# A change to a kernel

A Trainium2 kernel in Tile. Each change is traced through the code before it is run; then its result is given, and at the end why.

## The inputs

From the reference program:

~~~python
D_MODEL = 1024
BATCH = 1
SEQ = 2048
DEPTH = 1
CTX_LEN = 256
GRID_W = 64
N_MIXERS = 4
BRANCH_W = D_MODEL // 2
MIX_W = N_MIXERS * BRANCH_W
HEAD_DIM = 64
N_HEADS_A = BRANCH_W // HEAD_DIM
A_CONV = 4
RG_C = 8.0
B_CONV = 3
C_CONV = 31
POOL_WINDOWS = (2, 4, 8, 16)
POOL_GROUP = BRANCH_W // len(POOL_WINDOWS)
N_IN_SLOTS = 11
IN_W = N_IN_SLOTS * BRANCH_W
RMS_EPS = 1e-6
LN_EPS = 1e-5
kernel_name = "hybrid_parallel_group_flow_backbone"
_drawn_inputs = setup_inputs
def setup_inputs(seed: int = 0) -> dict:
    key = jax.random.key(seed)
    ks = jax.random.split(key, 26)
    f32 = jnp.float32
    nrm = lambda k, shape, s: jax.random.normal(k, shape, f32) * s
    u = jax.random.uniform(ks[12], (DEPTH, 2, BRANCH_W), f32, minval=0.9, maxval=0.999)
    pa = u ** (1.0 / RG_C)
    a_lam = jnp.log(pa) - jnp.log1p(-pa)
    return {
        "x": nrm(ks[0], (BATCH, SEQ, D_MODEL), 1.0),
        "c": nrm(ks[1], (BATCH, D_MODEL), 1.0),
        "ctx": nrm(ks[2], (BATCH, CTX_LEN, D_MODEL), 1.0),
        "c_ctx": nrm(ks[3], (D_MODEL,), 1.0),
        "mod_w": nrm(ks[4], (DEPTH, D_MODEL, 3 * D_MODEL), 0.5 * D_MODEL ** -0.5),
        "mod_b": nrm(ks[5], (DEPTH, 3 * D_MODEL), 0.02),
        "norm_g": 1.0 + nrm(ks[6], (DEPTH, D_MODEL), 0.05),
        "w_in": nrm(ks[7], (DEPTH, D_MODEL, IN_W), D_MODEL ** -0.5),
        "w_out": nrm(ks[8], (DEPTH, MIX_W, D_MODEL), MIX_W ** -0.5),
        "a_conv": nrm(ks[9], (DEPTH, 2, A_CONV, BRANCH_W), A_CONV ** -0.5),
        "a_wr": nrm(ks[10], (DEPTH, 2, N_HEADS_A, HEAD_DIM, HEAD_DIM), HEAD_DIM ** -0.5),
        "a_br": nrm(ks[11], (DEPTH, 2, BRANCH_W), 0.1),
        "a_wi": nrm(ks[13], (DEPTH, 2, N_HEADS_A, HEAD_DIM, HEAD_DIM), HEAD_DIM ** -0.5),
        "a_bi": nrm(ks[14], (DEPTH, 2, BRANCH_W), 0.1),
        "a_lam": a_lam,
        "b_conv": nrm(ks[15], (DEPTH, B_CONV, BRANCH_W), B_CONV ** -0.5),
        "c_conv": nrm(ks[16], (DEPTH, C_CONV, BRANCH_W), C_CONV ** -0.5),
        "c_ln_g": 1.0 + nrm(ks[17], (DEPTH, BRANCH_W), 0.05),
        "c_ln_b": nrm(ks[18], (DEPTH, BRANCH_W), 0.02),
        "c_pw": nrm(ks[19], (DEPTH, BRANCH_W, BRANCH_W), BRANCH_W ** -0.5),
        "c_pw_b": nrm(ks[20], (DEPTH, BRANCH_W), 0.02),
        "d_w": nrm(ks[21], (DEPTH, len(POOL_WINDOWS), POOL_GROUP, POOL_GROUP), POOL_GROUP ** -0.5),
        "d_b": nrm(ks[22], (DEPTH, len(POOL_WINDOWS), POOL_GROUP), 0.02),
        "d_scale": 1.0 + nrm(ks[23], (DEPTH, BRANCH_W), 0.1),
        "final_g": 1.0 + nrm(ks[24], (D_MODEL,), 0.05),
    }
def setup_inputs(seed=0):
    import zlib
    import numpy as np
    out = dict(_drawn_inputs(seed))
    spreads = {}
    factors = {'ctx': 200.0,
     'a_br': 8.0,
     'a_bi': 5.6,
     'c_ln_g': 22.802,
     'c_ln_b': 55.519,
     'c_pw_b': 41.663,
     'd_b': 8.0,
     'd_scale': 6.321,
     'c_ctx': 2.73}
    for name, (base, spread) in spreads.items():
        noise = np.random.default_rng([zlib.crc32(name.encode()), seed]).standard_normal(out[name].shape)
        drawn = base * np.exp(spread * noise) if base else spread * noise
        out[name] = __import__('jax').numpy.asarray(drawn.astype(out[name].dtype))
    for name, factor in factors.items():
        out[name] = (out[name] * factor).astype(out[name].dtype)
    return out
~~~

## The kernel

This version passes the check below.

~~~python
from contextlib import ExitStack
import concourse.bass as bass
import concourse.tile as tile
from concourse import mybir
from concourse.masks import make_identity
from concourse._compat import with_exitstack
F32 = mybir.dt.float32
F32R = mybir.dt.float32r
AF = mybir.ActivationFunctionType
ALU = mybir.AluOpType
MUL, ADD, SUB = ALU.mult, ALU.add, ALU.subtract
P = 128
T = 2048
D = 1024
TC = 256
W = 512
NK = D // P
NQ = W // P
NB = T // 512
GW = 64
GR = T // GW
WINS = (2, 4, 8, 16)
RG_C = 8.0
RMS_EPS = 1e-6
LN_EPS = 1e-5
R_C, R_CK, R_MODB, R_NG, R_ACONV, R_BR, R_BI, R_LAM, R_BCONV, R_CCONV = 0, 2, 4, 10, 12, 20, 22, 24, 26, 29
R_LNG, R_LNB, R_PWB, R_DB, R_DSC, R_ALL = 60, 61, 62, 63, 64, 65
R_EARLY = 12
URGENT = 1000000
JOBS = (
    "X0 Y0 c0 G6 B0 G1 G5 A0 D1 b0 G3 G0 C1 B1 A1 G7 G2 C2 c1 c2 G4 A2 C3 b1 B2 D0 D2 c3 A3 d0 D3 B3 a0 "
    "F2 d1 F0 a1 b2 F3 F1 a2 b3 d2"
)
VA, ZA, BB, BC, BV, ZB, CA, CG, ZC, DV, ZD = range(11)
@with_exitstack
def flow_backbone_kernel(
    ctx: ExitStack, tc: tile.TileContext, x, c, ctx_in, c_ctx, mod_w, mod_b, norm_g, w_in, w_out,
    a_conv, a_wr, a_br, a_wi, a_bi, a_lam, b_conv, c_conv, c_ln_g, c_ln_b, c_pw, c_pw_b,
    d_w, d_b, d_scale, final_g, inv_cnt, out,
):
    nc = tc.nc
    PSUM = bass.MemoryType.PSUM
    const = ctx.enter_context(tc.tile_pool(name="const", bufs=1))
    big = ctx.enter_context(tc.tile_pool(name="big", bufs=4))
    mid = ctx.enter_context(tc.tile_pool(name="mid", bufs=3))
    wst_p = ctx.enter_context(tc.tile_pool(name="wst", bufs=2))
    wp = ctx.enter_context(tc.tile_pool(name="wp", bufs=3))
    lru_p = ctx.enter_context(tc.tile_pool(name="lru", bufs=4))
    acc_p = ctx.enter_context(tc.tile_pool(name="acc", bufs=1))
    zp = ctx.enter_context(tc.tile_pool(name="zp", bufs=3))
    bp = ctx.enter_context(tc.tile_pool(name="bp", bufs=2))
    sm = ctx.enter_context(tc.tile_pool(name="sm", bufs=2))
    dram = ctx.enter_context(tc.tile_pool(name="dram", bufs=1, space=bass.MemoryType.DRAM))
    pm = ctx.enter_context(tc.tile_pool(name="pm", bufs=4, space=PSUM))
    pa = ctx.enter_context(tc.tile_pool(name="pa", bufs=2, space=PSUM))
    pg = ctx.enter_context(tc.tile_pool(name="pg", bufs=2, space=PSUM))
    def l4(name, dt=F32, shape=(P, 1024)):
        return lru_p.tile(list(shape), dt, tag="l4", name=name)
    def z2(name, shape=(P, 512)):
        return zp.tile(list(shape), F32, tag="z2", name=name)
    def b2(name):
        return bp.tile([P, 512], F32, tag="b2", name=name)
    def mid_t(name, shape, dt=F32):
        return mid.tile(list(shape), dt, tag="mid", name=name)
    def main_ps(name):
        return pm.tile([P, 512], F32, tag="pm", name=name)
    def aux_ps(name):
        return pa.tile([P, 512], F32, tag="pa", name=name)
    def gate_ps(name):
        return pg.tile([P, 512], F32, tag="pg", name=name)
    def follow(later, earlier, reason):
        dep = mybir.DependencyInfo(mybir.DependencyClass.NoSync, mybir.DependencyReason.DATA)
        tc.add_manual_dep(later.ins, earlier.ins.name, dep, reason=reason)
    def split(hi, lo, src, sub=None):
        nc.scalar.activation(hi, src, AF.Copy)
        (sub or nc.vector).tensor_tensor(lo, src, hi.bitcast(F32), op=SUB)
    rows1 = z2("rows1", shape=(R_EARLY, W))
    for eng, r, n, src in (
        (nc.scalar, R_C, 2, c.rearrange("b (h w) -> (b h) w", w=W)),
        (nc.scalar, R_CK, 2, c_ctx.rearrange("(h w) -> h w", w=W)),
        (nc.gpsimd, R_MODB, 6, mod_b.rearrange("l (h w) -> (l h) w", w=W)),
        (nc.gpsimd, R_NG, 2, norm_g.rearrange("l (h w) -> (l h) w", w=W)),
    ):
        with tc.high_priority(offset=3 * URGENT):
            eng.dma_start(rows1[r : r + n, :], src)
    modw_t = [big.tile([P, NK, D], F32, tag="big", name=f"modw{part}") for part in range(2)]
    def load_modw(kk):
        for part in (1, 0):
            e = part * D + 256 * kk
            nc.sync.dma_start(
                modw_t[part][:, :, 256 * kk : 256 * kk + 256],
                mod_w[0, :, e : e + 256].rearrange("(k p) e -> p k e", p=P),
            )
    xs = [[l4(f"xt{i}") for i in range(4)]]
    def load_x(b):
        for i in range(4):
            nc.sync.dma_start(xs[b][i], x[0, (4 * b + i) * P : (4 * b + i + 1) * P, :])
    with tc.high_priority(offset=2 * URGENT):
        load_modw(0)
        load_x(0)
        for kk in range(1, 4):
            load_modw(kk)
    ident = const.tile([P, P], F32, name="ident")
    with tc.high_priority(offset=3 * URGENT):
        make_identity(nc, ident)
    onesm = const.tile([P, P], F32R, name="onesm")
    nc.scalar.activation(onesm, ident, AF.Copy, bias=1.0 / W, scale=0.0)
    fixed = const.tile([P, 4], F32, name="fixed")
    ones2, eps_rms, eps_ln = fixed[:, 0:2], fixed[:, 2:3], fixed[:, 3:4]
    for t, v in ((ones2, 1.0), (eps_rms, RMS_EPS), (eps_ln, LN_EPS)):
        nc.vector.memset(t, v)
    pt = const.tile([P, NQ, R_ALL], F32, name="pt")
    def par(r, q):
        return pt[:, q, r : r + 1]
    def transpose_rows(rows, r0, n):
        ps = aux_ps("pps")
        for q in range(NQ):
            nc.tensor.transpose(ps[:, q * P : q * P + n], rows[:, q * P : (q + 1) * P], ident[:n, :n])
        nc.vector.tensor_copy(pt[:, :, r0 : r0 + n], ps.rearrange("p (q n) -> p q n", n=P)[:, :, :n])
    with tc.high_priority(offset=3 * URGENT):
        transpose_rows(rows1, 0, R_EARLY)
    sc = const.tile([P, NK, 2], F32, name="sc")
    schl = const.tile([P, NK, 4], F32R, name="schl")
    pick = const.tile([4, 2], F32, name="pick")
    nc.vector.tensor_tensor(pick, ident[:4, 0:2], ident[:4, 2:4], op=ADD)
    modw_hl = big.tile([P, 2, 2, NK, 256], F32R, tag="big", name="modwhl")
    gk = const.tile([P, NK], F32, name="gk")
    mb = const.tile([P, 24], F32, name="mb")
    with tc.high_priority(offset=3 * URGENT):
        for w in range(2):
            r = R_C + 2 * w
            nc.scalar.activation(sc[:, :, w].rearrange("p (h q) -> p q h", q=NQ), pt[:, :, r : r + 2], AF.Silu)
        split(schl[:, :, 0:2], schl[:, :, 2:4], sc)
    nc.vector.tensor_copy(gk.rearrange("p (h q) -> p q h", q=NQ), pt[:, :, R_NG : R_NG + 2])
    nc.vector.tensor_copy(mb.rearrange("p (h q) -> p q h", q=NQ), pt[:, :, R_MODB : R_MODB + 6])
    mod = const.tile([P, 3, NK, 2], F32, name="mod")
    smul = const.tile([P, NK, 2], F32, name="smul")
    def mod_products(which, w, acc):
        nc.vector.tensor_scalar(acc, w(0), sc[:, 0, which : which + 1], None, op0=MUL)
        for k in range(1, NK):
            nc.vector.scalar_tensor_tensor(acc, w(k), sc[:, k, which : which + 1], acc, op0=MUL, op1=ADD)
    def mod_sums(part, e0, n, which, acc):
        ps = aux_ps("modps")
        for e in range(n):
            nc.tensor.matmul(ps[:, 2 * e : 2 * e + 2], lhsT=acc[:, e * P : (e + 1) * P], rhs=ones2, start=True, stop=True)
        m = part * NK + e0
        nc.vector.tensor_tensor(mod[:, part, e0 : e0 + n, which], ps[:, : 2 * n : 2], mb[:, m : m + n], op=ADD)
    def mod_scale(s, which):
        return nc.vector.scalar_tensor_tensor(smul[:, s, which], mod[:, 1, s, which], 1.0, gk[:, s], op0=ADD, op1=MUL)
    mod_end = [None]
    def modulation_pair(kk):
        cols = slice(256 * kk, 256 * kk + 256)
        ps = aux_ps("modps")[:4, :]
        for part in (1, 0):
            for h in range(2):
                ks = slice(4 * h, 4 * h + 4)
                hi, lo = (modw_hl[:, part, i, ks] for i in range(2))
                split(hi, lo, modw_t[part][:, ks, cols])
                for n, t in enumerate((hi, lo)):
                    for k in range(4):
                        nc.tensor.matmul(
                            ps[:, 256 * part : 256 * part + 256], lhsT=schl[:, 4 * h + k, :], rhs=t[:, k, :],
                            start=(h == 0 and n == 0 and k == 0), stop=(h == 1 and n == 1 and k == 3),
                        )
        row = b2("modrow")[:4, :]
        nc.vector.tensor_copy(row, ps)
        pt2 = aux_ps("modpt")
        for e in range(4):
            nc.tensor.matmul(pt2[:, 2 * e : 2 * e + 2], lhsT=row[:, e * P : (e + 1) * P], rhs=pick, start=True, stop=True)
        e0 = 2 * kk
        for part in (1, 0):
            nc.vector.tensor_tensor(
                mod[:, part, e0 : e0 + 2], pt2[:, 4 * part : 4 * part + 4].rearrange("p (k w) -> p k w", w=2),
                mb[:, part * NK + e0 : part * NK + e0 + 2].unsqueeze(2).broadcast_to([P, 2, 2]), op=ADD,
            )
        for w in range(2):
            mod_end[0] = mod_scale(slice(2 * kk, 2 * kk + 2), w)
    def mod_tile(part, e, which, acc, ws):
        n = NK // len(ws)
        for i, t in enumerate(ws):
            r, col = i * n * P, part * D + e * P
            nc.sync.dma_start(t, mod_w[0, r : r + n * P, col : col + P].rearrange("(k p) e -> p k e", p=P))
        mod_products(which, lambda k: ws[k // n][:, k % n, :], acc)
    def prepare(xs, which, dst, junk, first=None):
        n = len(xs)
        ss = sm.tile([P, 2, 4], F32, tag="ss", name="ss")
        rs = sm.tile([P, 4], F32, tag="rs", name="rs")
        for i in range(n):
            for u in range(2):
                half = xs[i][:, 512 * u : 512 * (u + 1)]
                if first is None and u == 1:
                    nc.vector.scalar_tensor_tensor(junk(i, u), half, 1.0, half, op0=MUL, op1=MUL, accum_out=ss[:, u, i : i + 1])
                else:
                    nc.scalar.activation(junk(i, u), half, AF.Square, accum_out=ss[:, u, i : i + 1])
        ss = ss[:, 0, :], ss[:, 1, :]
        nc.vector.tensor_tensor(ss[0][:, :n], ss[0][:, :n], ss[1][:, :n], op=ADD)
        ss = ss[0]
        nc.scalar.activation(rs[:, :n], ss[:, :n], AF.Sqrt, bias=eps_rms, scale=1.0 / D)
        nc.vector.reciprocal(rs[:, :n], rs[:, :n])
        for i in range(n):
            scaled = nc.vector.tensor_scalar(xs[i], xs[i], rs[:, i : i + 1], None, op0=MUL)
            if first is None:
                follow(scaled, mod_end[0], "the modulation goes first")
        m = n * P
        for kk in range(NK // 2):
            if first is not None:
                with tc.high_priority(offset=URGENT):
                    first(kk)
            hi, lo = dst(kk)
            for u in range(2):
                k = 2 * kk + u
                hf = z2("hf")[:, :m]
                ps = gate_ps("xps") if u == 1 or first is not None else aux_ps("xps")
                src = ps[:, :m]
                for i in range(n):
                    nc.tensor.transpose(ps[:, i * P : (i + 1) * P], xs[i][:, k * P : (k + 1) * P], ident)
                if u == 0 and first is None:
                    nc.vector.tensor_scalar(
                        hf, src, smul[:, k, which : which + 1], mod[:, 0, k, which : which + 1], op0=MUL, op1=ADD
                    )
                else:
                    nc.scalar.activation(
                        hf, src, AF.Identity, bias=mod[:, 0, k, which : which + 1], scale=smul[:, k, which : which + 1]
                    )
                split(hi[:, u], lo[:, u], hf)
    hb = []
    def prepare_block(b, xs, first=None):
        t = big.tile([P, NK, 2, 512], F32R, tag="big", name=f"hb{b}")
        prepare(
            xs, 0, lambda kk: (t[:, 2 * kk : 2 * kk + 2, 0, :], t[:, 2 * kk : 2 * kk + 2, 1, :]),
            lambda i, u: t[:, 2 * i + u, u, :] if b > 0 else gate_ps("xsq"), first,
        )
        hb.append(t)
    def load_w(slot, q, spare=False, sub=None):
        col = slot * W + q * P
        res = []
        with tc.high_priority(offset=URGENT):
            for hf in range(2):
                ws = wst_p.tile([P, 4, P], F32, tag="wst", name="ws")
                r = hf * 512
                nc.sync.dma_start(ws, w_in[0, r : r + 512, col : col + P].rearrange("(k p) e -> p k e", p=P))
                if spare and hf == 1:
                    both = acc_p.tile([P, 2, 4, P], F32R, tag="acc", name="whl")
                    wh, wl = both[:, 0], both[:, 1]
                else:
                    wh = wp.tile([P, 4, P], F32R, tag="wh", name="wh")
                    wl = wp.tile([P, 4, P], F32R, tag="wl", name="wl")
                split(wh, wl, ws, sub)
                res.append((wh, wl))
        return res
    def passes(w, k):
        wh, wl = w[k // 4]
        return ((wh[:, k % 4, :], 0), (wh[:, k % 4, :], 1), (wl[:, k % 4, :], 0))
    def project(slot, q, evac):
        w = load_w(slot, q)
        for pr in range(2):
            ps = [main_ps(f"ps{slot}_{q}_{2 * pr + u}") for u in range(2)]
            for k in range(NK):
                for n, (wk, part) in enumerate(passes(w, k)):
                    for u in range(2):
                        nc.tensor.matmul(
                            ps[u], lhsT=wk, rhs=hb[2 * pr + u][:, k, part, :],
                            start=(k == 0 and n == 0), stop=(k == NK - 1 and n == 2),
                        )
            with tc.high_priority(offset=URGENT):
                for u in range(2):
                    evac(2 * pr + u, ps[u])
    def project_two(jobs, before=lambda b: None):
        ws = [load_w(slot, q, j == 1, nc.gpsimd if len(hb) == 1 else None) for j, (slot, q, _) in enumerate(jobs)]
        for b in range(NB):
            before(b)
            for j, (slot, q, evac) in enumerate(jobs):
                ps = main_ps(f"ps{slot}_{q}_{b}")
                for k in range(NK):
                    for n, (wk, part) in enumerate(passes(ws[j], k)):
                        nc.tensor.matmul(
                            ps, lhsT=wk, rhs=hb[b][:, k, part, :],
                            start=(k == 0 and n == 0), stop=(k == NK - 1 and n == 2),
                        )
                with tc.high_priority(offset=URGENT):
                    evac(b, ps)
    st = const.tile([P, NQ, 2], F32, name="st")
    def gate_weights(q):
        gw = bp.tile([P, 4, P], F32, tag="b2", name="gw")
        nc.gpsimd.memset(gw, 0.0)
        for g, src in enumerate((a_wr, a_wi)):
            for hh in range(2):
                s = slice(hh * 64, hh * 64 + 64)
                nc.sync.dma_start(
                    gw[s, :, s].rearrange("p (n g) o -> p n g o", g=2)[:, :, g, :],
                    src[0, :, 2 * q + hh].rearrange("n i o -> i n o"),
                )
        return gw
    def split_gate_weights(q):
        gh = sm.tile([P, 4, P], F32R, tag="gwh", name="gwh", bufs=1)
        gl = sm.tile([P, 4, P], F32R, tag="gwl", name="gwl", bufs=1)
        split(gh, gl, gate_weights(q))
        return gh, gl
    last_act = [None]
    def lru_block(v, base, n, q, d, gw, init, tile4):
        w0 = R_ACONV + 4 * d
        o = base if d == 0 else base + 3
        xc = tile4("xc")
        nc.vector.tensor_scalar(xc, v[:, o : o + n], par(w0, q), None, op0=MUL)
        for k in range(1, 4):
            nc.vector.scalar_tensor_tensor(xc, v[:, o + k : o + k + n], par(w0 + k, q), xc, op0=MUL, op1=ADD)
        if n == TC:
            terms = ((gw, xc),)
        else:
            xh, xl = tile4("xh", F32R), tile4("xl", F32R)
            split(xh, xl, xc)
            terms = ((gw[0], xh), (gw[0], xl), (gw[1], xh))
        sig = []
        for g, bias in ((1, R_BI + d), (0, R_BR + d)):
            pss = []
            for u in range(0, n, 512):
                m = min(512, n - u)
                ps = gate_ps("gps")[:, :m]
                for i, (w, xx) in enumerate(terms):
                    nc.tensor.matmul(
                        ps, lhsT=w[:, 2 * d + g, :], rhs=xx[:, u : u + m], start=(i == 0), stop=(i == len(terms) - 1)
                    )
                pss.append((u, m, ps))
            dst = tile4("gate")
            for u, m, ps in pss:
                nc.scalar.activation(dst[:, u : u + m], ps, AF.Sigmoid, bias=par(bias, q))
            sig.append(dst)
        ig, r = sig
        a = tile4("a")
        nc.scalar.activation(a, r, AF.Exp, scale=nsp8[:, q, d : d + 1])
        nc.scalar.activation(r, r, AF.Tanh, scale=sp8[:, q, d : d + 1])
        nc.vector.tensor_tensor(ig, ig, xc, op=MUL)
        nc.scalar.activation(xc, a, AF.Square)
        nc.vector.scalar_tensor_tensor(xc, xc, 1.0, r, op0=ADD, op1=MUL)
        last_act[0] = nc.scalar.activation(xc, xc, AF.Sqrt)
        nc.vector.tensor_tensor(ig, ig, xc, op=MUL)
        if d == 0:
            nc.vector.tensor_tensor_scan(xc, a, ig, init, op0=MUL, op1=ADD)
        else:
            nc.vector.tensor_tensor_scan(xc[:, ::-1], a[:, ::-1], ig[:, ::-1], init, op0=MUL, op1=ADD)
        return xc
    def dram_t(name):
        return [dram.tile([P, 1024], F32, name=f"{name}_{pr}", tag=f"{name}_{pr}") for pr in range(2)]
    y_d = {(g, q): dram_t(f"y{g}{q}") for g in "abcd" for q in range(NQ)}
    dv_d = [dram_t(f"dv{q}") for q in range(NQ)]
    u_d = [dram_t(f"u{q}") for q in range(NQ)]
    cat_d = [dram.tile([P, 4, 16, P], F32, name=f"cat{b}", tag=f"cat{b}") for b in range(NB)]
    def to_cat(b, ch, y):
        nc.gpsimd.dma_start(cat_d[b][:, :, ch, :], y.rearrange("p (i t) -> p i t", t=P))
    def gated(g, q):
        ch = 4 * "abcd".index(g) + q
        def one(b, ps):
            sz = z2("sz")
            nc.scalar.activation(sz, ps, AF.Silu)
            if g == "c":
                nc.gpsimd.dma_start(y_d[g, q][b // 2][:, 512 * (b % 2) : 512 * (b % 2 + 1)], sz)
                return
            yt = z2("yt")
            nc.sync.dma_start(yt, y_d[g, q][b // 2][:, 512 * (b % 2) : 512 * (b % 2 + 1)])
            nc.vector.tensor_tensor(sz, sz, yt, op=MUL)
            to_cat(b, ch, sz)
        return one
    def c_slots(q):
        v = mid_t("vc", (P, T + 30))
        nc.gpsimd.memset(v[:, 0:15], 0.0)
        nc.gpsimd.memset(v[:, T + 15 : T + 30], 0.0)
        def ev_g(b, ps):
            nc.scalar.activation(v[:, 15 + 512 * b : 15 + 512 * (b + 1)], ps, AF.Sigmoid)
        def ev_a(b, ps):
            s = v[:, 15 + 512 * b : 15 + 512 * (b + 1)]
            nc.vector.tensor_tensor(s, ps, s, op=MUL)
        return v, ev_g, ev_a
    def c_conv31(v, q):
        for pr in range(2):
            o = 1024 * pr
            acc = acc_p.tile([P, 1024], F32, tag="acc", name="cacc")
            nc.vector.tensor_scalar(acc, v[:, o : o + 1024], par(R_CCONV, q), None, op0=MUL)
            for k in range(1, 31):
                nc.vector.scalar_tensor_tensor(acc, v[:, o + k : o + k + 1024], par(R_CCONV + k, q), acc, op0=MUL, op1=ADD)
            nc.gpsimd.dma_start(u_d[q][pr], acc)
    def group_c(q):
        v, ev_g, ev_a = c_slots(q)
        project(CG, q, ev_g)
        project(CA, q, ev_a)
        c_conv31(v, q)
    with tc.high_priority(offset=URGENT):
        prepare_block(0, xs[0], modulation_pair)
    def mid_pair():
        xm = [mid_t(f"xm{i}", (P, 2, D)) for i in range(2)]
        return [xm[i // 2][:, i % 2, :] for i in range(4)]
    xs.append(mid_pair())
    load_x(1)
    xs.append([l4(f"xt{i}") for i in range(4)])
    load_x(2)
    xs.append(mid_pair())
    load_x(3)
    def next_block(b):
        if b > 0:
            with tc.high_priority(offset=URGENT):
                prepare_block(b, xs[b])
    v0, ev_g, ev_a = c_slots(0)
    project_two([(CG, 0, ev_g), (CA, 0, ev_a)], next_block)
    rows2 = z2("rows2", shape=(R_ALL - R_EARLY, W))
    for r, n, src in (
        (R_ACONV, 8, a_conv.rearrange("l n k w -> (l n k) w")), (R_BR, 2, a_br.rearrange("l n w -> (l n) w")),
        (R_BI, 2, a_bi.rearrange("l n w -> (l n) w")), (R_LAM, 2, a_lam.rearrange("l n w -> (l n) w")),
        (R_BCONV, 3, b_conv.rearrange("l k w -> (l k) w")), (R_CCONV, 31, c_conv.rearrange("l k w -> (l k) w")),
        (R_LNG, 1, c_ln_g), (R_LNB, 1, c_ln_b), (R_PWB, 1, c_pw_b), (R_DB, 1, d_b.rearrange("l g w -> l (g w)")),
        (R_DSC, 1, d_scale),
    ):
        nc.sync.dma_start(rows2[r - R_EARLY : r - R_EARLY + n, :], src)
    transpose_rows(rows2, R_EARLY, R_ALL - R_EARLY)
    lam = pt[:, :, R_LAM : R_LAM + 2]
    sp8 = const.tile([P, NQ, 2], F32, name="sp8")
    nsp8 = const.tile([P, NQ, 2], F32, name="nsp8")
    softplus = const.tile([P, 3, NQ, 2], F32, name="softplus")
    l1, l2, l3 = (softplus[:, i] for i in range(3))
    nc.scalar.activation(l1, lam, AF.Abs)
    nc.scalar.activation(l1, l1, AF.Exp, scale=-1.0)
    nc.vector.tensor_scalar(l2, l1, 2.0, None, op0=ADD)
    nc.vector.reciprocal(l2, l2)
    nc.vector.tensor_tensor(l1, l1, l2, op=MUL)
    nc.vector.tensor_tensor(l2, l1, l1, op=MUL)
    nc.vector.memset(l3, 1.0 / 19.0)
    for n in (17, 15, 13, 11, 9, 7, 5, 3, 1):
        nc.vector.tensor_tensor(l3, l3, l2, op=MUL)
        nc.vector.tensor_scalar(l3, l3, 1.0 / n, None, op0=ADD)
    nc.vector.tensor_tensor(l3, l3, l1, op=MUL)
    nc.vector.tensor_scalar(l2, lam, -1.0, 0.0, op0=MUL, op1=ALU.max)
    nc.vector.scalar_tensor_tensor(l3, l3, 2.0, l2, op0=MUL, op1=ADD)
    nc.vector.tensor_scalar(sp8, l3, RG_C, None, op0=MUL)
    nc.vector.tensor_scalar(nsp8, l3, -RG_C, None, op0=MUL)
    def context():
        def ctx_tiles():
            t = l4("lctx", shape=(P, 4, TC))
            it = iter(range(4))
            return lambda name: t[:, next(it), :]
        ct = [l4(f"ct{i}") for i in range(2)]
        for i in range(2):
            nc.sync.dma_start(ct[i], ctx_in[0, i * P : (i + 1) * P, :])
        hc = [mid_t(f"hc{i}", (P, 4, 2, TC), F32R) for i in range(2)]
        def dst(kk):
            t = hc[kk // 2][:, 2 * (kk % 2) : 2 * (kk % 2) + 2]
            return t[:, :, 0, :], t[:, :, 1, :]
        with tc.high_priority(offset=URGENT):
            prepare(ct, 1, dst, lambda i, u: gate_ps("xsq"))
        vx = []
        for q in range(NQ):
            w = load_w(VA, q)
            if q % 2 == 0:
                vx.append(l4("vctx", shape=(P, 2, 6 + TC)))
                nc.gpsimd.memset(vx[-1], 0.0)
            ps = aux_ps("psc")[:, :TC]
            for k in range(NK):
                for n, (wk, part) in enumerate(passes(w, k)):
                    nc.tensor.matmul(
                        ps, lhsT=wk, rhs=hc[k // 4][:, k % 4, part, :],
                        start=(k == 0 and n == 0), stop=(k == NK - 1 and n == 2),
                    )
            with tc.high_priority(offset=URGENT):
                nc.scalar.activation(vx[-1][:, q % 2, 3 : 3 + TC], ps, AF.Copy)
        for q in range(NQ):
            gw = gate_weights(q)
            for d in range(2):
                y = lru_block(vx[q // 2][:, q % 2, :], 0, TC, q, d, gw, 0.0, ctx_tiles())
                nc.vector.tensor_copy(st[:, q, d : d + 1], y[:, TC - 1 : TC] if d == 0 else y[:, 0:1])
    def group_a(q):
        v = mid_t("va", (P, T + 6))
        nc.gpsimd.memset(v[:, 0:3], 0.0)
        nc.gpsimd.memset(v[:, T + 3 : T + 6], 0.0)
        def evac(b, ps):
            nc.scalar.activation(v[:, 3 + 512 * b : 3 + 512 * (b + 1)], ps, AF.Copy)
        project(VA, q, evac)
        gw = split_gate_weights(q)
        last = const.tile([P, 1], F32, name=f"lastf{q}")
        lastb = const.tile([P, 1], F32, name=f"lastb{q}")
        for pr in range(2):
            y = lru_block(v, 1024 * pr, 1024, q, 0, gw, st[:, q, 0:1] if pr == 0 else last, l4)
            if pr == 0:
                nc.vector.tensor_copy(last, y[:, 1023:1024])
            nc.gpsimd.dma_start(y_d["a", q][pr], y)
        for pr in (1, 0):
            y = lru_block(v, 1024 * pr, 1024, q, 1, gw, st[:, q, 1:2] if pr == 1 else lastb, l4)
            if pr == 1:
                nc.vector.tensor_copy(lastb, y[:, 0:1])
            for u in range(2):
                s = slice(512 * u, 512 * (u + 1))
                yf = b2("yf2")
                nc.sync.dma_start(yf, y_d["a", q][pr][:, s])
                nc.vector.tensor_tensor(yf, y[:, s], yf, op=ADD)
                nc.gpsimd.dma_start(y_d["a", q][pr][:, s], yf)
    def group_b(q):
        v = mid_t("vb", (P, T + 2))
        nc.gpsimd.memset(v[:, 0:1], 0.0)
        nc.gpsimd.memset(v[:, T + 1 : T + 2], 0.0)
        def ev_c(b, ps):
            nc.scalar.activation(v[:, 1 + 512 * b : 1 + 512 * (b + 1)], ps, AF.Copy)
        def ev_v(b, ps):
            s = v[:, 1 + 512 * b : 1 + 512 * (b + 1)]
            nc.vector.tensor_tensor(s, ps, s, op=MUL)
        def ev_b(b, ps):
            o = 512 * b
            cv = z2("cvb")
            nc.vector.tensor_scalar(cv, v[:, o : o + 512], par(R_BCONV, q), None, op0=MUL)
            for k in (1, 2):
                nc.vector.scalar_tensor_tensor(cv, v[:, o + k : o + k + 512], par(R_BCONV + k, q), cv, op0=MUL, op1=ADD)
            nc.vector.tensor_tensor(cv, ps, cv, op=MUL)
            nc.gpsimd.dma_start(y_d["b", q][b // 2][:, 512 * (b % 2) : 512 * (b % 2 + 1)], cv)
        project(BC, q, ev_c)
        project(BV, q, ev_v)
        project(BB, q, ev_b)
    def group_d(q):
        h = WINS[q] // 2
        g = mid_t("gd", (P, GR, GW))
        gf = g.rearrange("p r c -> p (r c)")
        def evac(b, ps):
            s = slice(512 * b, 512 * (b + 1))
            nc.scalar.activation(gf[:, s], ps, AF.Copy)
            if b % 2 == 1:
                s = slice(512 * (b - 1), 512 * (b + 1))
                nc.gpsimd.dma_start(dv_d[q][b // 2], gf[:, s])
        project(DV, q, evac)
        dw = sm.tile([P, P], F32, tag="dw", name="dw")
        nc.gpsimd.dma_start(dw, d_w[0, q])
        for rows, n in ((False, GW), (True, GR)):
            def along(t):
                return t.rearrange("p r c -> p c r") if rows else t
            t = along(g)
            if h > 1:
                pre = acc_p.tile([P, h - 1, GW] if rows else [P, GR, h - 1], F32, tag="acc", name="pre")
                pv = along(pre)
                nc.vector.tensor_copy(pv, t[:, :, 0 : h - 1])
                k = 1
                while k < h - 1:
                    rv = pv[:, :, ::-1]
                    nc.vector.tensor_tensor(rv[:, :, 0 : h - 1 - k], rv[:, :, 0 : h - 1 - k], rv[:, :, k : h - 1], op=ADD)
                    k *= 2
            k = 1
            while k < h:
                nc.vector.tensor_tensor(t[:, :, 0 : n - k], t[:, :, 0 : n - k], t[:, :, k:n], op=ADD)
                k *= 2
            rv = t[:, :, ::-1]
            nc.vector.tensor_tensor(rv[:, :, 0 : n - h], rv[:, :, 0 : n - h], rv[:, :, h:n], op=ADD)
            if h > 1:
                nc.vector.tensor_tensor(t[:, :, 1:h], t[:, :, 1:h], pv, op=ADD)
        dbs = sm.tile([P, 1], F32, tag="dbs", name="dbs")
        nc.vector.tensor_tensor(dbs, par(R_DB, q), par(R_DSC, q), op=MUL)
        for b in range(NB):
            o, s = 512 * (b % 2), gf[:, 512 * b : 512 * (b + 1)]
            ic = b2("ic")
            nc.sync.dma_start(ic, inv_cnt[q : q + 1, 512 * b : 512 * (b + 1)].broadcast_to([P, 512]))
            nc.vector.tensor_tensor(s, s, ic, op=MUL)
            dv = b2("dvr")
            nc.sync.dma_start(dv, dv_d[q][b // 2][:, o : o + 512])
            nc.vector.tensor_tensor(s, s, dv, op=SUB)
            ps = gate_ps("dps")
            nc.tensor.matmul(ps, lhsT=dw, rhs=s, start=True, stop=True)
            nc.scalar.activation(s, ps, AF.Identity, bias=dbs, scale=par(R_DSC, q))
            nc.gpsimd.dma_start(y_d["d", q][b // 2][:, o : o + 512], s)
    pw = []
    def finish_c(b):
        if not pw:
            for i in range(NQ):
                ws = wst_p.tile([P, W], F32, tag="wst", name="pws")
                load = nc.scalar.dma_start(ws, c_pw[0, i * P : (i + 1) * P, :])
                follow(load, last_act[0], "the tiles of the recurrence are free after its last block")
                t = l4("pw", F32R, (P, 2, W))
                nc.scalar.activation(t[:, 0, :], ws, AF.Copy)
                nc.vector.tensor_tensor(t[:, 1, :], ws, t[:, 0, :].bitcast(F32), op=SUB)
                pw.append(t)
        if True:
            o = 512 * (b % 2)
            u = mid_t("uc", (P, NQ, 512))
            uf = u.rearrange("p q t -> p (q t)")
            for q in range(NQ):
                nc.sync.dma_start(u[:, q, :], u_d[q][b // 2][:, o : o + 512])
            def column_mean(name, src, t):
                nc.vector.tensor_tensor(t[:, :1024], src[:, :1024], src[:, 1024:], op=ADD)
                nc.vector.tensor_tensor(t[:, :512], t[:, :512], t[:, 512:1024], op=ADD)
                hl = acc_p.tile([P, 2, 512], F32R, tag="acc", name="hl")
                split(hl[:, 0, :], hl[:, 1, :], t[:, :512])
                ps = aux_ps(name)
                for i in range(2):
                    nc.tensor.matmul(ps, lhsT=onesm, rhs=hl[:, i, :], start=(i == 0), stop=(i == 1))
                return ps
            s = mid_t("us", (P, T))
            mu = column_mean("mups", uf, s)
            for q in range(NQ):
                nc.vector.tensor_tensor(u[:, q, :], u[:, q, :], mu, op=SUB)
            nc.scalar.activation(s, uf, AF.Square)
            var = column_mean("varps", s, s)
            rs = s[:, :512]
            nc.scalar.activation(rs, var, AF.Sqrt, bias=eps_ln)
            nc.vector.reciprocal(rs, rs)
            for q in range(NQ):
                nc.vector.tensor_tensor(u[:, q, :], u[:, q, :], rs, op=MUL)
                nc.scalar.activation(u[:, q, :], u[:, q, :], AF.Silu, bias=par(R_LNB, q), scale=par(R_LNG, q))
            hi = mid_t("uh", (P, NQ, 512), F32R)
            lo = mid_t("ul", (P, NQ, 512), F32R)
            for q in range(NQ):
                split(hi[:, q, :], lo[:, q, :], u[:, q, :])
            for e in range(NQ):
                ps = aux_ps("pwps")
                es = slice(e * P, (e + 1) * P)
                for q in range(NQ):
                    for n, (w, a) in enumerate(((0, hi), (0, lo), (1, hi))):
                        nc.tensor.matmul(
                            ps, lhsT=pw[q][:, w, es], rhs=a[:, q, :], start=(q == 0 and n == 0), stop=(q == NQ - 1 and n == 2)
                        )
                y, zt = u[:, e, :], b2("zt")
                nc.sync.dma_start(zt, y_d["c", e][b // 2][:, o : o + 512])
                nc.scalar.activation(y, ps, AF.Identity, bias=par(R_PWB, e))
                nc.vector.tensor_tensor(y, y, zt, op=MUL)
                to_cat(b, 8 + e, y)
    def gate_mod(e):
        acc = sm.tile([P, P], F32, tag="macc", name="macc", bufs=1)
        mod_tile(2, e, 0, acc, [b2("mws").rearrange("p (k e) -> p k e", e=P) for _ in range(2)])
        mod_sums(2, e, 1, 0, acc)
    Z = {"a": ZA, "b": ZB, "c": ZC, "d": ZD}
    def z(g, q):
        project(Z[g], q, gated(g, q))
    run = {
        "A": group_a, "B": group_b, "C": group_c, "D": group_d, "F": finish_c, "G": gate_mod,
        "X": lambda _: context(), "Y": lambda _: c_conv31(v0, 0),
    }
    todo = JOBS.split()
    for job in todo:
        q = int(job[1])
        if job[0] in "abcd":
            z(job[0], q)
        else:
            run[job[0]](q)
    gps = aux_ps("gateT")
    gcol = sm.tile([P, NK], F32, tag="gcol", name="gcol", bufs=1)
    nc.vector.tensor_copy(gcol, mod[:, 2, :, 0])
    nc.tensor.transpose(gps[:NK, :P], gcol, ident)
    grow = sm.tile([NK, P], F32, tag="grow", name="grow", bufs=1)
    nc.vector.tensor_copy(grow, gps[:NK, :P])
    gd = dram.tile([NK, P], F32, name="gd", tag="gd")
    nc.sync.dma_start(gd, grow)
    project_two([(ZD, 3, gated("d", 3)), (ZA, 3, gated("a", 3))])
    GO = (1, 2, 3, 0)
    wo = {}
    for g in GO:
        t = big.tile([P, NQ, 2, D], F32R, tag="big", name=f"wo{g}")
        for q in range(NQ):
            for hf in range(2):
                s = slice(512 * hf, 512 * (hf + 1))
                with tc.high_priority(offset=URGENT):
                    ws = b2("wos") if hf and g in (3, 0) else wst_p.tile([P, 512], F32, tag="wst", name="wos")
                    nc.sync.dma_start(ws, w_out[0, (4 * g + q) * P : (4 * g + q + 1) * P, s])
                    split(t[:, q, 0, s], t[:, q, 1, s], ws)
        wo[g] = t
    gf = mid_t("gf", (P, 2, D))
    gate, fg = gf[:, 0, :], gf[:, 1, :]
    nc.sync.dma_start(gate, gd.rearrange("k p -> (k p)").unsqueeze(0).broadcast_to([P, D]))
    nc.sync.dma_start(fg, final_g.unsqueeze(0).broadcast_to([P, D]))
    for i in range(16):
        ps = [main_ps(f"yps{i}_{u}") for u in range(2)]
        xt = l4("xo")
        nc.sync.dma_start(xt, x[0, i * P : (i + 1) * P, :])
        last = i == 15
        parts = []
        if i == 0:
            first = [mid_t(f"c{h}0", (P, 4, 4, P), F32R) for h in "hl"]
        for j, g in enumerate(GO):
            if i > 0:
                ct = z2("cto", shape=(P, 4, P))
            else:
                if j % 2 == 0:
                    ct2 = l4("cto2", shape=(P, 2, 4, P))
                ct = ct2[:, j % 2]
            nc.sync.dma_start(ct, cat_d[i // 4][:, i % 4, 4 * g : 4 * g + 4, :])
            if i == 0:
                ch, cl = first[0][:, j], first[1][:, j]
            elif last and j == 3:
                both = acc_p.tile([P, 2, 4, P], F32R, tag="acc", name="chl")
                ch, cl = both[:, 0], both[:, 1]
            else:
                ch = wp.tile([P, 4, P], F32R, tag="wh", name="ch")
                cl = wp.tile([P, 4, P], F32R, tag="wl", name="cl")
            with tc.high_priority(offset=2 * URGENT if i == 0 else URGENT):
                split(ch, cl, ct)
            parts += [
                (a[:, q, :], wo[g][:, q, part, :]) for q in range(NQ) for a, part in ((ch, 0), (ch, 1), (cl, 0))
            ]
        yt = l4("yo")
        ss = sm.tile([P, 2], F32, tag="oss", name="oss")
        rs = sm.tile([P, 1], F32, tag="ors", name="ors")
        hs = [slice(512 * u, 512 * (u + 1)) for u in range(2)]
        for us in ((0,), (1,)) if last else ((0, 1),):
            for n, (a, w) in enumerate(parts):
                for u in us:
                    nc.tensor.matmul(ps[u], lhsT=a, rhs=w[:, hs[u]], start=(n == 0), stop=(n == len(parts) - 1))
            s = slice(512 * us[0], 512 * (us[-1] + 1))
            for u in us:
                nc.vector.tensor_tensor(yt[:, hs[u]], ps[u], gate[:, hs[u]], op=MUL)
            nc.vector.tensor_tensor(xt[:, s], xt[:, s], yt[:, s], op=ADD)
            nc.scalar.activation(yt[:, s], xt[:, s], AF.Square, accum_out=ss[:, us[0] : us[0] + 1])
        if last:
            nc.vector.tensor_tensor(ss[:, 0:1], ss[:, 0:1], ss[:, 1:2], op=ADD)
        nc.scalar.activation(rs, ss[:, 0:1], AF.Sqrt, bias=eps_rms, scale=1.0 / D)
        nc.vector.reciprocal(rs, rs)
        for s in hs if last else (slice(0, D),):
            nc.vector.scalar_tensor_tensor(xt[:, s], xt[:, s], rs, fg[:, s], op0=MUL, op1=MUL)
            nc.sync.dma_start(out[0, i * P : (i + 1) * P, s], xt[:, s])
_INS = ["x", "c", "ctx", "c_ctx", "mod_w", "mod_b", "norm_g", "w_in", "w_out", "a_conv", "a_wr", "a_br", "a_wi",
        "a_bi", "a_lam", "b_conv", "c_conv", "c_ln_g", "c_ln_b", "c_pw", "c_pw_b", "d_w", "d_b", "d_scale", "final_g"]
_OUTS = [((1, T, D), "float32")]
def _inverse_counts():
    import numpy as np
    r, cidx = np.arange(GR), np.arange(GW)
    res = np.zeros((len(WINS), T), np.float32)
    for i, w in enumerate(WINS):
        nr = np.clip(r + w // 2, 0, GR) - np.clip(r - w // 2, 0, GR)
        ncl = np.clip(cidx + w // 2, 0, GW) - np.clip(cidx - w // 2, 0, GW)
        res[i] = (1.0 / (nr[:, None] * ncl[None, :])).reshape(-1)
    return res
def kernel(**inputs):
    import numpy as _np
    import concourse.bacc as _bacc
    import concourse.tile as _tile
    from concourse import mybir as _mybir
    from concourse.bass_utils import run_bass_kernel_spmd as _run
    nc = _bacc.Bacc("TRN2", target_bir_lowering=False, num_devices=1)
    arrays, args = {}, []
    named = [(n, _np.ascontiguousarray(inputs[n])) for n in _INS] + [("inv_cnt", _inverse_counts())]
    for name, a in named:
        arrays[f"in_{name}_dram"] = a
        args.append(nc.dram_tensor(f"in_{name}_dram", a.shape, _mybir.dt.from_np(a.dtype), kind="ExternalInput").ap())
    for i, (shape, dtype) in enumerate(_OUTS):
        dt = _mybir.dt.from_np(_np.dtype(dtype))
        args.append(nc.dram_tensor(f"out_{i}_dram", shape, dt, kind="ExternalOutput").ap())
    with _tile.TileContext(nc, schedule_with_timeline_sim=True) as tc:
        flow_backbone_kernel(tc, *args)
    r = _run(nc, [arrays], core_ids=[0])
    got = tuple(r.results[0][f"out_{i}_dram"] for i in range(len(_OUTS)))
    return got[0]
~~~

## The check

Each version is built for the chip and then run in the instruction-level simulator with its race detector on. The run must end, and the outputs must be finite and agree with the reference within bounds. A version can fail by a data race, a semaphore race, a deadlock, NaN or inf, wrong values, a read of memory that it has not written, or a refusal by the build. The simulator fills memory that was never written with NaN and refuses most reads of bytes that still belong to an earlier tile. Tile gives a tile its slot at its first write; tiles of one tag take their slots in the order in which the code first writes them, while other ready work may be reordered; a deadlock over slots is found when the kernel is built.

## Change 1, to the kernel above

~~~diff
--- before.py
+++ after.py
@@ -281,21 +281,20 @@
                     evac(b, ps)
     st = const.tile([P, NQ, 2], F32, name="st")
     def gate_weights(q):
-        gw = bp.tile([P, 4, P], F32, tag="b2", name="gw")
-        nc.gpsimd.memset(gw, 0.0)
-        for g, src in enumerate((a_wr, a_wi)):
+        gw = bp.tile([P, 2, P], F32, tag="b2", name="gw")
+        for g, src in enumerate((a_wi, a_wr)):
             for hh in range(2):
-                s = slice(hh * 64, hh * 64 + 64)
+                o = 64 * (g ^ hh)
                 nc.sync.dma_start(
-                    gw[s, :, s].rearrange("p (n g) o -> p n g o", g=2)[:, :, g, :],
-                    src[0, :, 2 * q + hh].rearrange("n i o -> i n o"),
+                    gw[hh * 64 : hh * 64 + 64, :, o : o + 64], src[0, :, 2 * q + hh].rearrange("n i o -> i n o")
                 )
         return gw
     def split_gate_weights(q):
-        gh = sm.tile([P, 4, P], F32R, tag="gwh", name="gwh", bufs=1)
-        gl = sm.tile([P, 4, P], F32R, tag="gwl", name="gwl", bufs=1)
+        gh = sm.tile([P, 2, P], F32R, tag="gwh", name="gwh", bufs=1)
+        gl = sm.tile([P, 2, P], F32R, tag="gwl", name="gwl", bufs=1)
         split(gh, gl, gate_weights(q))
         return gh, gl
+    HALVES = (slice(0, 64), slice(64, 128))
     last_act = [None]
     def lru_block(v, base, n, q, d, gw, init, tile4):
         w0 = R_ACONV + 4 * d
@@ -310,30 +309,32 @@
             xh, xl = tile4("xh", F32R), tile4("xl", F32R)
             split(xh, xl, xc)
             terms = ((gw[0], xh), (gw[0], xl), (gw[1], xh))
-        sig = []
-        for g, bias in ((1, R_BI + d), (0, R_BR + d)):
-            pss = []
-            for u in range(0, n, 512):
-                m = min(512, n - u)
-                ps = gate_ps("gps")[:, :m]
-                for i, (w, xx) in enumerate(terms):
+        ig, rx = tile4("gate"), tile4("gate")
+        for u in range(0, n, 512):
+            m = min(512, n - u)
+            us = slice(u, u + m)
+            pss = [gate_ps("gps")[:, :m] for _ in range(2)]
+            for i, (w, xx) in enumerate(terms):
+                for hh, hs in enumerate(HALVES):
                     nc.tensor.matmul(
-                        ps, lhsT=w[:, 2 * d + g, :], rhs=xx[:, u : u + m], start=(i == 0), stop=(i == len(terms) - 1)
+                        pss[hh], lhsT=w[hs, d, :], rhs=xx[hs, us], start=(i == 0), stop=(i == len(terms) - 1)
                     )
-                pss.append((u, m, ps))
-            dst = tile4("gate")
-            for u, m, ps in pss:
-                nc.scalar.activation(dst[:, u : u + m], ps, AF.Sigmoid, bias=par(bias, q))
-            sig.append(dst)
-        ig, r = sig
+            for hh, hs in enumerate(HALVES):
+                other = HALVES[1 - hh]
+                nc.scalar.activation(ig[hs, us], pss[hh][hs], AF.Sigmoid, bias=par(R_BI + d, q)[hs])
+                nc.scalar.activation(rx[other, us], pss[hh][other], AF.Sigmoid, bias=brx[other, q, d : d + 1])
         a = tile4("a")
-        nc.scalar.activation(a, r, AF.Exp, scale=nsp8[:, q, d : d + 1])
-        nc.scalar.activation(r, r, AF.Tanh, scale=sp8[:, q, d : d + 1])
+        def of_rx(dst, func, k):
+            for hh, hs in enumerate(HALVES):
+                other = HALVES[1 - hh]
+                nc.scalar.activation(dst[hs], rx[other], func, scale=spx[other, k, q, d : d + 1])
+        of_rx(a, AF.Exp, 1)
         nc.vector.tensor_tensor(ig, ig, xc, op=MUL)
-        nc.scalar.activation(xc, a, AF.Square)
-        nc.vector.scalar_tensor_tensor(xc, xc, 1.0, r, op0=ADD, op1=MUL)
-        last_act[0] = nc.scalar.activation(xc, xc, AF.Sqrt)
-        nc.vector.tensor_tensor(ig, ig, xc, op=MUL)
+        of_rx(xc, AF.Tanh, 0)
+        nc.scalar.activation(rx, a, AF.Square)
+        nc.vector.scalar_tensor_tensor(rx, rx, 1.0, xc, op0=ADD, op1=MUL)
+        last_act[0] = nc.scalar.activation(rx, rx, AF.Sqrt)
+        nc.vector.tensor_tensor(ig, ig, rx, op=MUL)
         if d == 0:
             nc.vector.tensor_tensor_scan(xc, a, ig, init, op0=MUL, op1=ADD)
         else:
@@ -411,8 +412,8 @@
         nc.sync.dma_start(rows2[r - R_EARLY : r - R_EARLY + n, :], src)
     transpose_rows(rows2, R_EARLY, R_ALL - R_EARLY)
     lam = pt[:, :, R_LAM : R_LAM + 2]
-    sp8 = const.tile([P, NQ, 2], F32, name="sp8")
-    nsp8 = const.tile([P, NQ, 2], F32, name="nsp8")
+    spx = const.tile([P, 2, NQ, 2], F32, name="spx")
+    brx = const.tile([P, NQ, 2], F32, name="brx")
     softplus = const.tile([P, 3, NQ, 2], F32, name="softplus")
     l1, l2, l3 = (softplus[:, i] for i in range(3))
     nc.scalar.activation(l1, lam, AF.Abs)
@@ -428,8 +429,11 @@
     nc.vector.tensor_tensor(l3, l3, l1, op=MUL)
     nc.vector.tensor_scalar(l2, lam, -1.0, 0.0, op0=MUL, op1=ALU.max)
     nc.vector.scalar_tensor_tensor(l3, l3, 2.0, l2, op0=MUL, op1=ADD)
-    nc.vector.tensor_scalar(sp8, l3, RG_C, None, op0=MUL)
-    nc.vector.tensor_scalar(nsp8, l3, -RG_C, None, op0=MUL)
+    for hh, hs in enumerate(HALVES):
+        other = HALVES[1 - hh]
+        nc.scalar.activation(spx[other, 0], l3[hs], AF.Copy, scale=RG_C)
+        nc.scalar.activation(spx[other, 1], l3[hs], AF.Copy, scale=-RG_C)
+        nc.scalar.activation(brx[other], pt[hs, :, R_BR : R_BR + 2], AF.Copy)
     def context():
         def ctx_tiles():
             t = l4("lctx", shape=(P, 4, TC))
~~~

### Trace

1. The diff, in order.
 - `gate_weights`: `gw` becomes [P,2,P] in tag `b2`. The memset goes, and `g` now runs over (a_wi, a_wr) with column offset `64 * (g ^ hh)`.
 - `split_gate_weights`: `gh` and `gl` shrink to [P,2,P]. `HALVES` is new.
 - `lru_block`, gates: `ig` and `rx` are both taken from `tile4("gate")` before one loop over `u`. Each `u` takes two `pg` banks, runs 64-row matmuls and four Sigmoids on partition halves.
 - `lru_block`, tail: `of_rx` reads `rx` from the other half. `xc` takes the Tanh, and `rx` takes the Square and Sqrt.
 - Constants: `sp8` and `nsp8` become `spx` [P,2,NQ,2]. `brx` [P,NQ,2] is new. Both are filled by ScalarE copies across halves.

2. Is all of `gw` written without the memset? The four (g,hh) trips are:
 - (0,0): rows 0-63, columns 0-63, holding wi of the even head.
 - (0,1): rows 64-127, columns 64-127, holding wi of the odd head.
 - (1,0): rows 0-63, columns 64-127, holding wr of the even head.
 - (1,1): rows 64-127, columns 0-63, holding wr of the odd head.

 The middle index covers both directions n. All four quarters are written, so `split` reads no stale byte. The source rearranged to "i n o" is [64,2,64], matching the destination.

3. Do the products land where they are read?
 - `pss[0]` uses K=64 rows 0-63 and M=128. Its output rows 0-63 are the input gate of the even head, and rows 64-127 are r of the even head.
 - `pss[1]` gives r of the odd head in rows 0-63 and the input gate of the odd head in rows 64-127.
 - `ig[hs]` reads `pss[hh][hs]`, which is the input gate of head hh in its own half.
 - `rx[other]` reads `pss[hh][other]`, which is r of head hh in the opposite half.

 Its bias `brx[other]` was copied from `pt[hs, :, R_BR : R_BR + 2]`, the same head. The values match.

4. Do the scales match the swapped halves? `spx[other, 0]` is 8·l3[hs] and `spx[other, 1]` is -8·l3[hs]. `of_rx` writes `dst[hs]` from `rx[other]` with `spx[other, k, ...]`, so `a[hs]` = exp(-8·sp·r) for the right channel, unswapped. Then `xc` = tanh(z) and `rx` = a², followed by (a²+1)·tanh(z) = 1-a². `ig` multiplies by the old `xc` before the Tanh overwrites it, a write-after-read that Tile tracks. The arithmetic is the old arithmetic.

5. Operand rules. All engine operands start at partition 0 or 64 and span 64. Pointer bias and scale share the input's partitions. Both matmul operands start at the same row, 0 or 64. The two row tiles write separate PSUM tiles; the Trainium skill's PSUM page forbids different row tiles hitting one bank at once, and `pss[0]` and `pss[1]` are two slots of `pg`, hence two banks. Each accumulation group has its own `start` and its own bank, so neither clears the other's bits. No refusal shows here.

6. Names: `spx` and `brx` are bound after `lru_block` is defined but before `context()` runs, so the closure resolves. Constant space grows by tens of bytes while `gh`, `gl` shrink by 1 KiB each per partition.

7. Context call, n=256. `ctx_tiles` hands out four slices of one tile. The requests are `xc`, `gate`, `gate`, `a`, exactly four, so the iterator suffices. The loop has one trip, `u=0`, taking two `pg` slots. `terms` is `((gw, xc),)`. It drains: nothing later in this block is needed for the Sigmoids to start.

8. `group_a`, n=1024, with `tile4 = l4`. Tag `l4` sits in `lru_p`, `bufs=4`. In first-write order:
 - `xc`: slot 1, live through `ig *= xc`.
 - `xh`: slot 2, read by the matmuls of `u=0` and `u=512`.
 - `xl`: slot 3, read by the same two trips.
 - `ig`: slot 4, first written by the Sigmoid of `u=0`, hh=0.
 - `rx`: a fifth tile, first written by the next Sigmoid, `rx[other, us]`, also at `u=0`.

 Does any of the first four free up in time for `rx`? `xc` and `ig` are needed until after the gates. `xh` and `xl` are released only after the matmuls of `u=512`.

9. Can the `u=512` matmuls run before `rx` is written? They need two fresh `gate_ps` tiles. `pg` has `bufs=2`, and both slots hold the `u=0` pair. `pss[0]` of `u=0` has the readers `ig[0:64]` and `rx[64:128]`; `pss[1]` has `ig[64:128]` and `rx[0:64]`. Each bank therefore has a reader that writes `rx`, so neither is released before `rx` owns a slot.

 The cycle is: first write of `rx` → release of `xh` or `xl` → matmuls of `u=512` → release of a `u=0` `pg` slot → Sigmoid into `rx`.

10. Could reordering escape it? Even if every other `l4` tile were already free, the block alone has five live tiles for four slots. Priorities cannot place a `u=512` matmul without a PSUM slot, and matmuls write only to the tile given.

11. Why was the old order free of this? There, one gate ran both `u` trips into two banks, and its Sigmoids wrote only the first gate tile (slot 4), which freed both banks. The second gate's matmuls then ran over both trips and finished the reads of `xh` and `xl` before the second gate tile was first written. The fifth tile took a released slot. Swapping the nesting removed exactly that order.

12. Remaining places. `last_act` still names the Sqrt, now on `rx`. In `finish_c` the follow edge keeps the load after that activation, but `scan` still comes later and slot tracking orders the `pw` tiles. Nothing new there. `st` copies still read `xc`, the returned tile.

13. Weighing: layout, biases, scales and PSUM banks all check out. The slot cycle in the first `group_a` block (job `A0`) holds on every schedule, since it depends only on `bufs=4`, `bufs=2` and the reader lists. The forecast is a deadlock over slots, found when the kernel is built, before any value is computed.

Verdict before the run: it deadlocks (chance of passing: 3 in 100).

### Result

The version deadlocked.

~~~text
DeadlockException: Deadlock detected!
Tile dw_5848 (needed by I-5849, InstDMACopy from kernel.py::528) is waiting for a slot of tag 'dw' (without tag= or offset=, a tile's tag is its name) of pool 'sm' (bufs=2); all of that tag's slots are held by dw_2597, dw_5683.
Tile dbs_5866 (needed by I-5867, InstTensorTensor from kernel.py::551) is waiting for a slot of tag 'dbs' (without tag= or offset=, a tile's tag is its name) of pool 'sm' (bufs=2); all of that tag's slots are held by dbs_2609, dbs_5687.
Tile gps_2297 (needed by I-2299, InstMatmult from kernel.py::319) is waiting for a slot of tag 'pg' of pool 'pg' (bufs=2); all of that tag's slots are held by gps_2285, gps_2286.
Tile gate_2284 (needed by I-2294, InstActivation from kernel.py::325) is waiting for a slot of tag 'l4' of pool 'lru' (bufs=4); all of that tag's slots are held by gate_2283, xc_2274, xh_2279, xl_2280.
Tile vc_3857 (needed by I-3858, InstMemset from kernel.py::366) is waiting for a slot of tag 'mid' of pool 'mid' (bufs=3); all of that tag's slots are held by gd_2478, va_2144, va_3491.
Tile ps6_2_0_3988 (needed by I-3990, InstMatmult from kernel.py::261) is waiting for a slot of tag 'pm' of pool 'pm' (bufs=4); all of that tag's slots are held by ps7_2_0_3872, ps7_2_1_3873, ps7_2_2_3924, ps7_2_3_3925.
Tile wh_4166 (needed by I-4168, InstActivation from kernel.py::75) is waiting for a slot of tag 'wh' (without tag= or offset=, a tile's tag is its name) of pool 'wp' (bufs=3); all of that tag's slots are held by wh_3978, wh_3984, wh_4160.
Tile ws_4288 (needed by I-4289, InstDMACopy from kernel.py::241) is waiting for a slot of tag 'wst' of pool 'wst' (bufs=2); all of that tag's slots are held by ws_4164, ws_4282.
If the tiles on a line above must be live at the same time, raise bufs= for their tag or give some of them another tag.
  line 738, in kernel: with _tile.TileContext(nc, schedule_with_timeline_sim=True) as tc:
~~~

## Trying a fix

Steps 8 and 9 found this. `gate_2284` is `rx`, refused by `gate_2283`, `xc_2274`, `xh_2279` and `xl_2280`; `gps_2297` belongs to `u=512`, refused by `gps_2285` and `gps_2286`. A repair must finish every matmul before `rx` needs a slot; idle-order `pa` banks supply room.

~~~diff
--- before.py
+++ after.py
@@ -311,8 +311,10 @@
             terms = ((gw[0], xh), (gw[0], xl), (gw[1], xh))
         ig, rx = tile4("gate"), tile4("gate")
-        for u in range(0, n, 512):
+        banks = []
+        for u, bank in zip(range(0, n, 512), (gate_ps, aux_ps)):
             m = min(512, n - u)
             us = slice(u, u + m)
-            pss = [gate_ps("gps")[:, :m] for _ in range(2)]
+            pss = [bank("gps")[:, :m] for _ in range(2)]
+            banks.append((us, pss))
             for i, (w, xx) in enumerate(terms):
                 for hh, hs in enumerate(HALVES):
@@ -320,8 +322,9 @@
                         pss[hh], lhsT=w[hs, d, :], rhs=xx[hs, us], start=(i == 0), stop=(i == len(terms) - 1)
                     )
-            for hh, hs in enumerate(HALVES):
-                other = HALVES[1 - hh]
-                nc.scalar.activation(ig[hs, us], pss[hh][hs], AF.Sigmoid, bias=par(R_BI + d, q)[hs])
-                nc.scalar.activation(rx[other, us], pss[hh][other], AF.Sigmoid, bias=brx[other, q, d : d + 1])
+        for us, pss in banks:
+                for hh, hs in enumerate(HALVES):
+                    other = HALVES[1 - hh]
+                    nc.scalar.activation(ig[hs, us], pss[hh][hs], AF.Sigmoid, bias=par(R_BI + d, q)[hs])
+                    nc.scalar.activation(rx[other, us], pss[hh][other], AF.Sigmoid, bias=brx[other, q, d : d + 1])
         a = tile4("a")
         def of_rx(dst, func, k):
~~~

With two banks from `pg` and two from `pa`, all twelve matmuls of a block run before any Sigmoid, so `xh` and `xl` free slots for `rx` and `a`; four `l4` tiles then remain live. No space is added. `pa` is now shared with `modps`, and `finish_c` takes its banks only after `A3`, so program order has no cycle. The half-partition activations, not yet run, are the remaining risk. Chance of passing: 84 in 100.

The patched version passed the check.

The pass confirms that the slot cycle is gone. It does not prove either hunk group alone, and the patched version was not run on a chip. The patch cures the fault for the check; `group_a` now takes both `pa` banks, so `modps` may wait. "must finish every matmul" is too strong: finishing the readers of `xl` alone would free a slot, and the message names more `bufs` or another tag as other ways. "before any Sigmoid" is false: the Sigmoids of `u=0` into `ig` need no matmul of `u=512`, while those into `rx` wait for a slot, which the end of the `u=512` reads of `xl` can free.

## Why change 1 failed

The rule comes from the stated check and the message: a tile gets its slot at its first write, and a cycle of such waits stops the build. Before the change, the Sigmoids that freed both `pg` banks wrote one gate tile, which took the fourth slot, so the second gate's matmuls could release `xh` and `xl` ahead of the fifth tile's first write.

On a chip. The build stops while the instructions are being ordered, so no program exists and nothing reaches a chip.

The trace in hindsight. The forecast held, and steps 8, 9 and 11 decided it. The first sentence of step 5 is false as worded: each matmul writes all 128 partitions of its `pss` tile, and products such as `ig` times `xc` span 128. Step 8 ends the life of `xc` too early: after `ig` is multiplied by it, the same tile takes the Tanh and then the scan's result. The verdict rests on neither.

The recounts hold: four `tile4` requests in the context call, 1 KiB less for each of `gh` and `gl`, and 32 bytes more of constants. The patched version keeps the half-swapped layout, `spx` and `brx`, so its pass supports what steps 2 to 4 find about them in the simulator.

To carry over. When a change reorders the first write of a tile or the last uses of the tiles that share its tag, list the tiles that hold the slots of that tag at that write. If no slot is free, check that one of those tiles can be released without work that itself waits, through the slots of any pool, on that same write.
